# A change to a kernel

A Trainium2 kernel in raw Bass. Each change is traced through the code before it is run; then its result is given, and at the end why.

## The inputs

From the reference program:

~~~python
D_MODEL = 1024
BATCH = 1
SEQ = 256
DEPTH = 1
HEAD_DIM = 64
NSA_HEADS = D_MODEL // (2 * HEAD_DIM)
NSA_KV_GROUPS = max(1, NSA_HEADS // 4)
NSA_HPG = NSA_HEADS // NSA_KV_GROUPS
NSA_CMP_LEN = 32
NSA_CMP_STRIDE = 16
NSA_CMP_HID = 128
NSA_SEL_BLOCK = 64
NSA_SEL_TOP = 16
NSA_WINDOW = 512
NSA_Q_CHUNK = 64
MOBA_HEADS = D_MODEL // (2 * HEAD_DIM)
MOBA_BLOCK = 256
MOBA_TOP = 3
MOBA_Q_CHUNK = 32
N_EXPERTS = 32
TOP_K = 4
D_FF = 1024
SWIGLU_LIMIT = 7.0
SWIGLU_ALPHA = 1.702
MOE_BLOCK = 128
EPS = 1e-6
NEG = -1e30
FORCE_SCORE = 1e4
NSA_W = NSA_HEADS * HEAD_DIM
NSA_KV_W = NSA_KV_GROUPS * HEAD_DIM
MOBA_W = MOBA_HEADS * HEAD_DIM
MIX_W = NSA_W + MOBA_W
IN_WIDTHS = (NSA_W, NSA_KV_W, NSA_KV_W, NSA_KV_W, NSA_KV_W, NSA_KV_W, NSA_KV_W,
             3 * NSA_HEADS, MOBA_W, MOBA_W, MOBA_W)
IN_W = sum(IN_WIDTHS)
_gather_blocks = jax.vmap(jax.vmap(lambda blocks, idx: blocks[idx]))
DEPTH_2 = 2
N_META = 16
N_MIXERS = 2
SB_HEADS = 16
Q_BLOCK = 128
LRU_BLOCKS = 8
def setup_inputs(seed=0):
    out = dict(first_inputs(seed))
    for name, value in second_inputs(seed + 1).items():
        if name != "x":
            out[name + "_2"] = value
    return out
def setup_inputs(seed=0):
    import zlib
    import numpy as np
    out = dict(_drawn_inputs(seed))
    spreads = {}
    factors = {'ada_b': 2.932,
     'ln1_g': 8.0,
     'ln2_g': 4.435,
     'nsa_q_gain': 8.0,
     'nsa_k_gain': 8.0,
     'nsa_cmp_pos': 3.545,
     'moba_q_gain': 8.0,
     'moba_k_gain': 8.0,
     'router_b': 3.46,
     'exp_b1': 8.0,
     'exp_b2': 42.502,
     'norm_mix_2': 3.074,
     'lru_conv_b_2': 49.584,
     'lru_b_rg_2': 200.0,
     'lru_b_ig_2': 163.539,
     'norm_final_2': 23.533,
     'norm_mlp_2': 6.531}
    for name, (base, spread) in spreads.items():
        noise = np.random.default_rng([zlib.crc32(name.encode()), seed]).standard_normal(out[name].shape)
        drawn = base * np.exp(spread * noise) if base else spread * noise
        out[name] = jnp.asarray(drawn.astype(out[name].dtype))
    for name, factor in factors.items():
        out[name] = (out[name] * factor).astype(out[name].dtype)
    return out
~~~

## The kernel

This version passes the check below. Parts that the changes do not touch are left out, as marked.

~~~python
from contextlib import ExitStack
import numpy as np
import concourse.bass as bass
from concourse import mybir
F32 = mybir.dt.float32
BF16 = mybir.dt.bfloat16
I32 = mybir.dt.int32
ALU = mybir.AluOpType
ACT = mybir.ActivationFunctionType
AX = mybir.AxisListType
ds = bass.ds
P = 128
# ... lines 13 to 17 left out
DH = 64
# ... lines 19 to 28 left out
RING = 4
# ... lines 30 to 32 left out
IN_W = 2840
Z_KC, Z_VC, Z_KS, Z_VS, Z_KW, Z_VW, Z_G, Z_QM, Z_KM, Z_VM = 512, 640, 768, 896, 1024, 1152, 1280, 1304, 1816, 2328
# ... lines 35 to 43 stand in the diff
           + [("lin", 0, c) for c in range(3)] + [("gates", 0, 0), ("lin", 0, 3)] + [("lout", 0, c) for c in range(2)]
           + [("up", 1, c) for c in range(8)] + [("down", 1, c) for c in range(8)])
B_QKV, B_WO, B_UP0, B_DOWN0, B_LIN, B_GATES, B_LIN3, B_LOUT, B_UP1, B_DOWN1 = 0, 6, 8, 16, 24, 27, 28, 29, 31, 39
DMAS_OF = {"wout": 4, "gates": 2, "mod": 2}
# ... lines 48 to 52 left out
PC_CONVB, PC_BRG, PC_BIG, PC_LAM, PC_NMIX, PC_NMLP, PC_NFIN, PC_GAIN, PC_POS = 128, 136, 144, 152, 160, 176, 192, 200, 204
# ... lines 54 to 62 left out
UNITS = 12
TOKEN_BANKS = (6, 7, 2, 3)
SCORES = 768
def slot_amounts(loads, first, amount):
    amount, out = list(amount), []
    for n, (kind, *_) in enumerate(loads):
        r = (first + n) % RING
        amount[r] += 16 * DMAS_OF.get(kind, 1)
        out.append((r, amount[r]))
    return out, amount
A_AT, A_AMOUNT = slot_amounts(A_LOADS, 0, [0] * RING)
B_AT, _ = slot_amounts(B_LOADS, A_N, [n + 16 * EXPERTS for n in A_AMOUNT])
def a_freed(n):
# ... lines 76 to 81 stand in the diff
    return ("w1_parts", p * 4 + (part + 1)) if part < 4 else ("w2_parts", p * 2 + (part - 3))
def b_freed(n):
    kind, layer, c = B_LOADS[n]
    if kind == "down" and c % 4 < 3:
        return "down_parts", 6 * layer + 3 * (c // 4) + c % 4 + 1
    if kind == "down":
        return "chunk_done", (N_DOWN0, N_DOWN1)[layer] + 4 * (c // 4 + 1)
    if kind == "gates":
        return "chunk_done", N_GATE + 16
    if kind == "lin" and c >= 2:
        return "chunk_done", N_GIN1 - 1 + 4 * (c - 1)
    first = {"qkv": N_QKV, "wo": N_WO, "lin": N_LIN, "lout": N_LOUT, "up": (N_UP0, N_UP1)[layer]}[kind]
# ... lines 94 to 101 left out
    def link(self, ins):
        ins.then_inc(self.sem, 1)
        self.n += 1
        self.eng.wait_ge(self.sem, self.base + self.n)
# ... lines 106 to 111 left out
        part = self.arena[:, self.at:self.at + words]
# ... lines 113 to 121 left out
class Memory:
    def __init__(self, nc, ctx):
        def sb(name, shape, dt=F32):
            return ctx.enter_context(nc.sbuf_tensor(name, shape, dt))
        self.ring = sb("ring", [P, RING, SLOT])
# ... lines 127 to 134 left out
        self.ones = sb("ones", [P, P])
# ... lines 136 to 149 left out
        self.cond = a.take(C)
        self.sig = a.take(C)
        self.condR = a.take(C, 32)
# ... lines 153 to 158 left out
        self.bias = a.take(4, SCORES)
# ... lines 160 to 174 left out
        self.hid = a.take(P)
        self.hid2 = a.take(P)
        self.hidT = a.take(P)
        self.cw2 = a.take(2, DH)
        self.kcn = a.take(2, DH)
        self.kcz = a.take(2, 16)
        self.cstat = a.take(8)
        self.cs = a.take(16, 16)
        self.ce = a.take(16, 16)
        self.cmx = a.take(4, 16)
        self.fac = a.take(3, 8)
        self.sums = a.take(3, 4)
# ... lines 187 to 192 stand in the diff
        self.sh_logit = a.take(EXPERTS)
        self.part = a.take(T)
# ... lines 195 to 234 left out
        self.index = a.take(EXPERTS)
# ... lines 236 to 275 left out
        self.lamc = a.take(4, C)
# ... lines 277 to 291 stand in the diff
logits_done top_ready gate_exp picked weights_ready ranks_done w_turned w_placed h2_turned h2_placed
# ... lines 293 to 296 left out
b_root b_rstd b_squared b_summed_up b_h_ready b_relu
# ... lines 298 to 304 stand in the diff
    def __init__(self, nc, ctx):
        self.sem = {name: ctx.enter_context(nc.semaphore(name)) for name in SEMAPHORES}
        self.loaded = [ctx.enter_context(nc.semaphore(f"loaded{s}")) for s in range(RING)]
# ... lines 308 to 312 left out
def program_sync(nc, sp, m, s, a):
    def slot(n):
        return m.ring[:, n, :]
    def source(kind, layer, c):
        if kind == "ada":
            src = a["ada_w"][0, 2 * P * c:2 * P * (c + 1), 2048 * layer:2048 * (layer + 1)]
            return [(slice(0, P), 4096, 2048, src.rearrange("(k p) n -> p k n", p=P))]
        if kind == "mod":
# ... lines 321 to 323 left out
        if kind == "in" and c < 2:
# ... lines 325 to 338 left out
        if kind == "down":
            half, group = c // 4, c % 4
# ... lines 341 to 367 left out
    for n, load_of in enumerate(A_LOADS):
# ... lines 369 to 378 left out
        elif n == RING - 1:
            small_parameters(1)
            for g, name in enumerate(GAINS):
                for h in range(2):
                    row = PC_GAIN - P + g
                    sp.dma_start(m.params[row:row + 1, 1, DH * h:DH * h + DH], a[name]).then_inc(s["p1_loaded"], 16)
# ... lines 385 to 392 left out
    def load_rest(j):
        expert, words = HELD[j]
        r = A_N % RING
        last = sp.value_load(m.lasts[0:1, expert - 1:expert], min_val=0, max_val=MAX_PASSES - 1)
        wait_for(pass_freed(last, 0))
        src = a["exp_w1"][0, expert, 0:2 * P, :].rearrange("(p k) n -> p (k n)", p=P)
        sp.dma_start(m.ring[:, r, words:SLOT], src[:, words:SLOT]).then_inc(s.rest_loaded, 16)
    def load_part(part, expert):
        if part < 4:
            r = (A_N + part) % RING
            src = a["exp_w1"][0, ds(expert, 1), 2 * P * part:2 * P * (part + 1), :]
            sp.dma_start(m.ring[:, r, :], src.rearrange("e (p k) n -> p (e k n)", p=P)).then_inc(s.loaded[r], 16)
# ... lines 405 to 408 left out
    for part in range(PASS_LOADS):
# ... lines 410 to 422 left out
        last = sp.value_load(m.lasts[0:1, ds(expert - 1, 1)], min_val=0, max_val=MAX_PASSES - 1)
        for part in range(from_part, PASS_LOADS):
# ... lines 425 to 441 left out
def program_gpsimd(nc, pool, m, s, a):
    g = nc.gpsimd
    chain = Chain(pool, s["pool_chain"])
    link = chain.link
    link(g.memset(m.ident[:], 0.0))
    link(g.affine_select(out=m.ident[:], in_=m.ident[:], pattern=[[-1, P]], compare_op=ALU.not_equal,
                         fill=1.0, base=0, channel_multiplier=1))
# ... lines 449 to 456 left out
    link(g.affine_select(out=m.dist[:, 0:P], in_=m.dist[:, 0:P], pattern=[[-1, P]], compare_op=ALU.is_ge,
                         fill=FAR, base=0, channel_multiplier=1))
    link(g.affine_select(out=m.dist[:, P:384], in_=m.dist[:, P:384], pattern=[[-1, 2 * P]],
                         compare_op=ALU.is_ge, fill=FAR, base=P, channel_multiplier=1))
    link(g.iota(m.cdist, pattern=[[P, 2], [-16, 16]], base=-15, channel_multiplier=1,
                allow_small_or_imprecise_dtypes=True))
    link(g.tensor_scalar(m.cdist, m.cdist, -0.5, None, ALU.add))
    link(g.affine_select(out=m.cdist, in_=m.cdist, pattern=[[P, 2], [-16, 16]], compare_op=ALU.is_ge,
                         fill=FAR, base=-31, channel_multiplier=1))
    link(g.memset(m.cmask, 1.0))
    link(g.affine_select(out=m.cmask, in_=m.cmask, pattern=[[P, 2], [0, 8], [-16, 16]],
                         compare_op=ALU.is_ge, fill=0.0, base=-31, channel_multiplier=1))
# ... lines 469 to 500 left out
    for u in range(UNITS):
        if u == 8:
            pool.wait_ge(s["heads_normed"], 5)
            pool.wait_ge(s["mod_ready"], 3)
# ... lines 505 to 518 left out
    link(g.affine_select(out=m.upper, in_=m.upper, pattern=[[1, P]], compare_op=ALU.is_gt, fill=0.0,
                         base=0, channel_multiplier=-1))
    link(g.iota(m.slots.rearrange("p (d n) -> p d n", d=2), pattern=[[0, 2], [1, CAP]], base=1,
                channel_multiplier=0, allow_small_or_imprecise_dtypes=True))
    link(g.iota(m.index, pattern=[[1, EXPERTS]], base=0, channel_multiplier=0,
                allow_small_or_imprecise_dtypes=True))
    link(g.iota(m.rowno, pattern=[[0, 1]], base=0, channel_multiplier=1,
                allow_small_or_imprecise_dtypes=True))
# ... lines 527 to 529 left out
        part = m.eye3[32 * q:32 * q + 32, :]
        link(g.affine_select(out=part, in_=part, pattern=[[-1, EXPERTS]], compare_op=ALU.is_equal,
                             fill=0.0, base=0, channel_multiplier=1))
# ... lines 533 to 540 left out
    for j, (expert, words) in enumerate(HELD):
        last = pool.value_load(m.lasts[0:1, expert - 1:expert], min_val=0, max_val=MAX_PASSES - 1)
# ... lines 543 to 553 left out
        put.then_inc(s.loaded[r], 16)
    pool.wait_ge(s["x2_ready"], C)
    link(g.memset(m.lower, -1.0))
    link(g.affine_select(out=m.lower, in_=m.lower, pattern=[[-1, P]], compare_op=ALU.is_ge, fill=0.0,
                         base=0, channel_multiplier=1))
    link(g.memset(m.mones, -1.0))
    link(g.memset(m.identb, 0.0))
    link(g.affine_select(out=m.identb, in_=m.identb, pattern=[[-1, P]], compare_op=ALU.not_equal,
                         fill=1.0, base=0, channel_multiplier=1))
    link(g.memset(m.bmask, 0.0))
    for at, n in ((0, TT), (TT, TT - P), (2 * TT - P, META)):
        part = m.bmask[:, at:at + n]
        link(g.affine_select(out=part, in_=part, pattern=[[1, n]], compare_op=ALU.is_gt, fill=NEG,
                             base=0, channel_multiplier=-1))
# ... lines 568 to 585 left out
def program_tensor(nc, pe, m, s, a):
    mm, turn = nc.tensor.matmul, nc.tensor.transpose
    ident = m.ident[:]
    bank = m.bank
    def a_slot(n):
        r, amount = A_AT[n]
        pe.wait_ge(s.loaded[r], amount)
        return m.ring[:, r, :]
    def b_slot(n):
        r, amount = B_AT[n]
        pe.wait_ge(s.loaded[r], amount)
# ... lines 597 to 615 left out
    def first_modulation(part):
        h, rows = part // 2, part % 2
        w = a_slot(A_LOADS.index(("mod", 0, part))).rearrange("p (n k f) -> p n k f", n=2, f=512)
        for k in range(4):
            for r in range(4):
                last = mm(bank(MOD_BANK[0])[32 * r:32 * r + 32, 256 * h:256 * h + 256], m.condR[:, 4 * rows + k, :],
                          w[:, r // 2, k, 256 * (r % 2):256 * (r % 2) + 256],
                          start=(rows == 0 and k == 0), stop=(rows == 1 and k == 3))
        last.then_inc(s["mod_parts"], 1)
    def turn_first_modulation(h):
        pe.wait_ge(s["mod_rows"], h + 1)
# ... lines 627 to 629 left out
        last.then_inc(s["mod_turned"], 1)
    def modulation_half(group, half):
        k, kk = half // 2, half % 2
        if group == 2 and half == 0:
            pe.wait_ge(s["mod_ready"], 3)
        w = a_slot(A_LOADS.index(("ada", group, k))).rearrange("p (k n) -> p k n", n=2048)
        for r in range(4):
            last = mm(bank(MOD_BANK[group])[32 * r:32 * r + 32, :], m.condR[:, half, :],
# ... lines 638 to 643 stand in the diff
            last = turn(bank(MOD_TURN_BANK[group])[:, P * q:P * q + P], m.modrow[:, P * q:P * q + P], ident)
        last.then_inc(s["mod_turned"], 1)
# ... lines 646 to 661 left out
    def project_half(v, wt, half, chunks):
        for k in chunks:
            if v == 0:
                pe.wait_ge(s["h_ready"], 4 * half + k + 1)
# ... lines 666 to 680 left out
    halves.append(a_slot(A_LOADS.index(("in", 0, 1))).rearrange("p (k n) -> p k n", n=D))
# ... lines 682 to 686 left out
    for v in range(4, 12):
        c, t = v // 2, v % 2
        w = IN_CHUNKS[c][1]
        if t == 0:
            wt = a_slot(A_LOADS.index(("in", 0, c)))[:, 0:8 * w].rearrange("p (k n) -> p k n", n=w)
        pe.wait_ge(s["z_copied"], v - 3)
        for k in range(C):
# ... lines 694 to 699 stand in the diff
                col = 256 * (i - i0) + P * t
                last = turn(bank(b)[:, col:col + P], m.z[:, t, at + P * i:at + P * i + P], ident)
# ... lines 702 to 733 left out
    for k in range(16):
        for v in range(2):
# ... lines 736 to 754 stand in the diff
        for i in range(4):
            at = 32 * (4 * t + i)
            last = mm(bank(1)[:, at:at + 32], m.qT[:, 0, i, P * t:P * t + P], m.kcz, start=True, stop=True)
    last.then_inc(s["cmp_scored"], 1)
# ... lines 759 to 781 left out
    def weigh(u):
# ... lines 783 to 793 left out
        for h in range(2):
            mm(out[rows[h], 0:T], m.z[:, 0, vals[h]:vals[h] + DH], pt[:, h, 0:T],
               start=(branch is None), stop=False)
        for h in range(2):
            last = mm(out[rows[h], P:T], m.z[:, 1, vals[h]:vals[h] + DH], pt[:, h, T:T + P],
                      start=False, stop=(branch != 0))
        last.then_inc(s["o_parts"], 1)
    def shift_terms():
        pe.wait_ge(s["maxed"], UNITS)
        pe.wait_ge(s["router_loaded"], 48)
        pe.wait_ge(s["sh_in_ready"], 1)
        mm(bank(1)[:, 0:EXPERTS], m.ones[0:1, :], m.rb[:], start=True, stop=False)
        mm(bank(1)[:, 0:EXPERTS], m.ones[:], m.sh_in, start=False, stop=True).then_inc(s["sh_made"], 1)
        pe.wait_ge(s["diag_ready"], 1)
        for h in range(2):
            last = mm(bank(3)[64 * h:64 * h + 64, :], m.ones[:, 0:64], m.diag[:, 4 * h:4 * h + 4, :], start=True,
# ... lines 810 to 812 left out
    pe.wait_ge(s["turned_dve"], 4)
# ... lines 814 to 833 stand in the diff
        if u >= 3:
            pe.wait_ge(s["flipped_dve"], u - 2)
            pe.wait_ge(s["flipped_act"], u - 2)
        if 2 <= u < UNITS + 2:
# ... lines 838 to 844 stand in the diff
            q, i, branch = unit_of(w_u)
# ... lines 846 to 849 left out
    def turn_tokens(c):
        pe.wait_ge(s["h_ready"], C + c + 1)
# ... lines 852 to 857 left out
    for n in range(C):
        if n % 4 == 0:
            w = a_slot(A_LOADS.index(("wout", 0, n // 4))).rearrange("p (k n) -> p k n", n=512)
# ... lines 861 to 887 left out
    pe.wait_ge(s["h_ready"], 2 * C)
    for c in range(4, C):
        last = logit_parts(c)
# ... lines 891 to 896 left out
        last = mm(bank(3)[:, EXPERTS * t:EXPERTS * t + EXPERTS], m.part[:, P * t:P * t + P], m.eye4, start=True,
                  stop=True)
# ... lines 899 to 954 left out
    def expert_pass(p, expert, first=False):
# ... lines 956 to 958 left out
        for part in range(2):
# ... lines 960 to 962 left out
        for kk in range(4):
            r = (A_N + kk) % RING
            pe.wait_ge(s.loaded[r], expert * 16 + (A_AMOUNT[r] + 16))
# ... lines 966 to 1026 left out
    def norm_sum(number):
        lo = first_token(number)
        pe.wait_ge(s["b_summed_up"], number + 1)
        mm(bank(7)[:, lo:TT], m.ones[:], m.sq[:, 0, lo:TT], start=True, stop=True).then_inc(s["norm_summed"], 1)
# ... lines 1031 to 1072 left out
        for part, (q0, at) in enumerate(((0, 0), (P, TT), (2 * P, 416))):
# ... lines 1074 to 1094 left out
    def mlp(layer, n_up, n_down, l_up, l_down, norm_number, relu_before):
# ... lines 1096 to 1100 left out
        for half in range(2):
            for group in range(4):
                w = b_slot(l_down + 4 * half + group)
                for q in range(4):
                    for k in range(C):
                        f = C * group + k
                        if half == 0 and q == 0:
                            pe.wait_ge(s["mlp_ready"], 32 * layer + f + 1)
# ... lines 1109 to 1127 left out
    def gate_input(n):
# ... lines 1129 to 1132 left out
        else:
            pe.wait_ge(s["r_ready"], C + n)
# ... lines 1135 to 1138 left out
    r, amount = B_AT[B_GATES]
    pe.wait_ge(s.loaded[r], amount)
    gates = m.ring[:, r, 0:2048].rearrange("p (g n j) -> p g n j", g=2, n=8)
    for g in range(2):
        for n in range(8):
            if g == 1:
                pe.wait_ge(s["r_ready"], n + 1)
            else:
                pe.wait_ge(s["u_ready"], n + 1)
# ... lines 1148 to 1152 left out
    pe.wait_ge(s["r_ready"], 16)
    w = b_slot(B_LOUT)
    for kh in range(2):
        for q in range(4):
            for k in range(4 * kh, 4 * kh + 4):
                if q == 0:
                    pe.wait_ge(s["lru_y"], k + 1)
# ... lines 1160 to 1172 left out
        last = mm(bank(4 + t)[:, 0:1], m.sq[:, C - 1, META + P * t:META + P * t + P], m.ones[:, 0:1], start=False,
                  stop=True)
    last.then_inc(s["norm_summed"], 1)
GELU_A, GELU_B = 0.044715, 0.7978845608028654
def program_scalar(nc, act, m, s, a):
    f = nc.scalar.activation
    bank = m.bank
    def copy(dst, src, name, scale=1.0):
        f(dst, src, ACT.Copy, scale=scale).then_inc(s[name], 1)
# ... lines 1182 to 1191 left out
    f(m.root[:, 0:T], bank(7)[:, 0:T], ACT.Sqrt, bias=m.eps[:], scale=1.0 / D).then_inc(s["root_ready"], 1)
    for v in range(12):
# ... lines 1194 to 1201 left out
        if t == 1 and c in HEAD_NORMS:
            _, heads, s0 = HEAD_NORMS[c]
            act.wait_ge(s["heads_ssq"], c + 1)
            f(m.hroot[:, :, s0:s0 + heads], m.ss[:, :, s0:s0 + heads], ACT.Sqrt, bias=m.eps[:],
              scale=1.0 / DH).then_inc(s["heads_root"], 1)
    act.wait_ge(s["z_copied"], 6)
    f(m.gates, m.z[:, :, Z_G:Z_G + 24], ACT.Sigmoid).then_inc(s["gates_ready"], 1)
    def queries(n, b, q, i0, gain):
        act.wait_ge(s["turned"], n + 1)
        f(m.qT[:, q, i0:i0 + 2, :], bank(b).rearrange("p (i t) -> p i t", i=2), ACT.Copy,
          scale=gain).then_inc(s["turned_act"], 1)
# ... lines 1213 to 1215 left out
    f(m.kA, bank(2).rearrange("p (b t) -> p b t", b=2), ACT.Copy,
      scale=m.prm[:, PC_GAIN + 1:PC_GAIN + 2]).then_inc(s["turned_act"], 1)
    queries(4, 0, 1, 0, m.gain8[:, 2:3])
    queries(6, 2, 1, 2, m.gain8[:, 2:3])
# ... lines 1220 to 1232 stand in the diff
            if branch != 0:
                o = i if q == 0 else 4 + i
                act.wait_ge(s["o_parts"], u - 3)
                copy(m.OT[:, o, :], bank(6)[:, 0:T], "o_copied")
        if u < UNITS:
# ... lines 1238 to 1241 left out
            for q, (at, n) in enumerate(((0, 256), (384, 256), (256, P), (640, P))):
                last = f(pr[:, at:at + n], sc[:, at:at + n], ACT.Exp, bias=m.nmax[:, u % 3, q:q + 1], scale=-1.0,
                         accum_out=m.sums[:, u % 3, q:q + 1])
            last.then_inc(s["exped"], 1)
        if 2 <= u < UNITS + 2:
# ... lines 1247 to 1265 left out
    f(m.root[:, 0:2], m.ps[:, 1:3, 0], ACT.Sqrt, bias=m.eps[:], scale=1.0 / D).then_inc(s["root_ready"], 1)
    place_tokens(1)
    act.wait_ge(s["top_ready"], 1)
    for t in range(2):
        f(m.ew[:, t, :], m.padded[:, t, 0:EXPERTS], ACT.Exp, bias=m.nbig[:, t:t + 1]).then_inc(s["gate_exp"], 1)
    nc.scalar.preload_act_table(ACT.Sigmoid)
    def expert_pass(p):
        act.wait_ge(s["g_ready"], p + 1)
        f(m.sg, m.g, ACT.Sigmoid, scale=1.702).then_inc(s["sg_ready"], 1)
# ... lines 1275 to 1291 left out
    def root(number):
        lo = first_token(number)
        act.wait_ge(s["norm_summed"], 3 + number)
        f(m.root[:, lo:TT], bank(7)[:, lo:TT], ACT.Sqrt, bias=m.eps[:], scale=1.0 / D).then_inc(s["b_root"], 1)
    for c in range(C):
        act.wait_ge(s["x2_ready"], c + 1)
        f(m.hn[:, c, :], m.xT[:, c, :], ACT.Copy,
          scale=m.prm[:, PC_NMIX + c:PC_NMIX + c + 1]).then_inc(s["b_h_ready"], 1)
    squares(0, "x2_ready", 0)
    root(0)
    def soft(i):
        act.wait_ge(s["b_clamped"], i + 1)
        f(m.za[:, i % 3], m.za[:, i % 3], ACT.Exp).then_inc(s["b_exp"], 1)
        act.wait_ge(s["b_exp"], i + 1)
        f(m.za[:, i % 3], m.za[:, i % 3], ACT.Ln, bias=m.ones[:, 0:1]).then_inc(s["b_ln"], 1)
# ... lines 1307 to 1309 left out
    for i in range(8):
# ... lines 1311 to 1314 left out
        f(m.w[:, i % 2], m.ps[:, q:q + 2, 0:432], ACT.Exp).then_inc(s["b_w"], 1)
# ... lines 1316 to 1319 left out
    def relu_squares(layer):
        lo = first_token(1 + 2 * layer)
        for n in range(32):
            act.wait_ge(s["b_relu"], 32 * layer + n + 1)
            f(m.mlp[:, n, lo:TT], m.relu[:, n % 8, lo:TT], ACT.Square).then_inc(s["mlp_ready"], 1)
# ... lines 1325 to 1334 stand in the diff
            f((m.r, m.ig)[g][:, n, :], bank((N_GATE + n) % 8)[:, 0:TT], ACT.Sigmoid,
# ... lines 1336 to 1344 stand in the diff
        half = slice(4 * h, 4 * h + 4)
        act.wait_ge(s["mult_in"], h + 1)
        f(m.th[:, half, :], m.th[:, half, :], ACT.Sqrt, scale=-1.0).then_inc(s["mult_root"], 1)
    def gate_square(chunks, count):
        act.wait_ge(s["chunk_dve"], 48 + count)
        f(m.g3[:, chunks, META:TT], m.gx[:, chunks, META:TT], ACT.Square).then_inc(s["gate_squared"], 1)
    def gate_tanh(chunks, count):
        act.wait_ge(s["gate_tanh_in"], count)
        f(m.g3[:, chunks, META:TT], m.g3[:, chunks, META:TT], ACT.Tanh,
          scale=GELU_A * GELU_B).then_inc(s["gate_tanh"], 1)
    gate_square(slice(0, 4), 4)
    gate_square(4, 5)
    gate_tanh(slice(0, 4), 1)
    gate_square(5, 6)
    gate_tanh(4, 2)
    gate_square(6, 7)
    gate_tanh(5, 3)
    gate_square(7, 8)
    gate_tanh(6, 4)
# ... lines 1364 to 1369 left out
    f(m.root[:, 0:2], m.ps[:, 4:6, 0], ACT.Sqrt, bias=m.eps[:], scale=1.0 / D).then_inc(s["b_root"], 1)
# ... lines 1371 to 1374 left out
def program_vector(nc, dve, m, s, a):
    v = nc.vector
    bank = m.bank
    chain = Chain(dve, s["dve_chain"])
    link = chain.link
# ... lines 1380 to 1388 left out
    v.tensor_copy(m.condR, m.cond.unsqueeze(2).to_broadcast([P, C, 32])).then_inc(s["cond_ready"], 1)
    def modulation_rows(group):
        dve.wait_ge(s["mod_parts"], 4 * group + 4)
        dve.wait_ge(s["mod_turned"], group + 1)
        v.tensor_copy(m.modrow, bank(MOD_BANK[group])).then_inc(s["mod_rows"], 1)
    def modulation(group):
        dve.wait_ge(s["mod_turned"], group + 2)
        src = bank(MOD_TURN_BANK[group]).rearrange("p (q r x) -> p r q x", q=4, r=4)[:, :, :, 0]
        dst = m.modT[:, 16 * group:16 * group + 16].rearrange("p (r q) -> p r q", r=4)
        bias = col(PC_ADAB + 16 * group, 16).rearrange("p (r q) -> p r q", r=4)
        v.tensor_tensor(dst, src, bias, ALU.add).then_inc(s["mod_ready"], 1)
        dve.wait_ge(s["mod_ready"], group + 2)
    def first_modulation(h):
        dve.wait_ge(s["mod_parts"], 2 * h + 2)
        cols = slice(256 * h, 256 * h + 256)
        v.tensor_copy(m.modrow[:, cols], bank(MOD_BANK[0])[:, cols]).then_inc(s["mod_rows"], 1)
        dve.wait_ge(s["mod_turned"], h + 1)
        src = bank(MOD_TURN_BANK[0])[:, cols].rearrange("p (q n r x) -> p n r q x", q=2, n=2, r=2)[:, :, :, :, 0]
        dst = m.modT[:, 0:16].rearrange("p (n h r q) -> p h n r q", n=2, h=2, r=2)[:, h]
        bias = col(PC_ADAB, 16).rearrange("p (n h r q) -> p h n r q", n=2, h=2, r=2)[:, h]
        v.tensor_tensor(dst, src, bias, ALU.add).then_inc(s["mod_ready"], 1)
        dve.wait_ge(s["mod_ready"], h + 1)
# ... lines 1411 to 1413 left out
        for c in range(4 * h, 4 * h + 4):
            v.tensor_scalar(m.hn[:, c, META:TT], m.hn[:, c, META:TT], m.affine[:, c:c + 1],
                            m.modT[:, M_SH1 + c:M_SH1 + c + 1], ALU.mult, ALU.add).then_inc(s["h_ready"], 1)
# ... lines 1417 to 1431 left out
    v.tensor_copy(m.prm[:, P:P + PARAM_ROWS[1]], bank(4)[:, P:P + PARAM_ROWS[1]]).then_inc(s["prm_ready"], 1)
# ... lines 1433 to 1438 stand in the diff
        zs, ss, rs = m.z[:, :, at:at + w], m.ss[:, :, s0:s0 + heads], m.hrstd[:, :, s0:s0 + heads]
        link(v.tensor_tensor(m.zsq[:, :, 0:w], zs, zs, ALU.mult))
        v.tensor_reduce(ss, m.zsq[:, :, 0:w].rearrange("p t (h d) -> p t h d", d=DH), AX.X,
# ... lines 1442 to 1444 left out
        for t in range(2):
            zt = m.z[:, t, at:at + w].rearrange("p (h d) -> p h d", d=DH)
# ... lines 1447 to 1452 stand in the diff
                    ALU.mult).then_inc(s["turned_dve"], 1)
# ... lines 1454 to 1471 left out
    dve.wait_ge(s["cmp_hidden"], 1)
# ... lines 1473 to 1494 stand in the diff
        last = v.tensor_scalar(m.kcz[rows, h, 0:15], bank(2)[rows, 256 + 32 * h:256 + 32 * h + 15],
                               m.prm[rows, PC_GAIN + 1:PC_GAIN + 2], None, ALU.mult)
    last.then_inc(s["cmp_kT"], 1)
    dve.wait_ge(s["cmp_scored"], 1)
    link(v.tensor_tensor(m.cs, bank(1)[:, 0:256].rearrange("p (a n) -> p a n", a=16),
# ... lines 1500 to 1507 stand in the diff
    gate = m.gates.rearrange("p t (h i j) -> p t i h j", h=2, i=4)
    link(v.tensor_tensor(m.cmx[:, 3, :].rearrange("p (t i h) -> p t i h", t=2, i=4),
                         m.cmx[:, 2, :].rearrange("p (t i h) -> p t i h", t=2, i=4), gate[:, :, :, :, 0], ALU.mult))
    link(v.tensor_tensor(m.ce, m.ce, m.cmask.rearrange("p a h n -> p (a h) n"), ALU.mult))
# ... lines 1512 to 1524 stand in the diff
            v.tensor_reduce(m.sh_in, m.rw_sh.rearrange("p c e -> p e c"), AX.X, ALU.add).then_inc(
                s["sh_in_ready"], 1)
        elif u == UNITS:
            modulation_rows(2)
        elif u == UNITS + 1:
            modulation(2)
            link(v.scalar_tensor_tensor(m.affine[:], m.modT[:, M_SC2:M_SC2 + C], 1.0, col(PC_LN2, C), ALU.add,
                                        ALU.mult))
        if u < UNITS:
# ... lines 1534 to 1538 left out
            sc, bias = m.scores[:, u % 2, :], m.bias[:, i, :]
            for q, (h, at, n) in enumerate(((0, 0, 256), (1, 0, 256), (0, 256, P), (1, 256, P))):
                cols = slice(384 * h + at, 384 * h + at + n)
                last = v.tensor_tensor_reduce(sc[:, cols], bank(b + h)[:, at:at + n], bias[:, cols], -1.0, LARGEST,
                                              ALU.add, ALU.min, m.nmax[:, u % 3, q:q + 1])
            last.then_inc(s["maxed"], 1)
        if 1 <= u <= UNITS:
# ... lines 1546 to 1573 left out
    for n in range(C):
# ... lines 1575 to 1583 left out
        v.tensor_scalar(m.hn[:, n, META:TT], xs, m.affine[:, n:n + 1], None, ALU.mult).then_inc(s["h_ready"], 1)
# ... lines 1585 to 1591 left out
        last = v.scalar_tensor_tensor(m.padded[:, t, 0:EXPERTS], bank(3)[:, EXPERTS * t:EXPERTS * t + EXPERTS],
                                      m.rstd[:, t:t + 1], m.sh_logit, ALU.mult, ALU.add)
    link(last)
    for t in range(2):
        last = v.max(m.top8[:, t, :], m.padded[:, t, 0:EXPERTS])
# ... lines 1597 to 1599 left out
        last = v.match_replace(m.marked[:, t, :], m.repl[:, t, :], m.padded[:, t, :], 3e38)
# ... lines 1601 to 1652 left out
    v.tensor_reduce(m.column[:, 1:2], code, AX.X, ALU.add).then_inc(s["planned"], 1)
    for c in range(1, CHUNKS):
        last = v.tensor_scalar(m.key[:, :, EXPERTS * c:EXPERTS * (c + 1)], m.key[:, :, 0:EXPERTS], -float(CAP * c),
                               None, ALU.add)
# ... lines 1657 to 1662 left out
        last = v.tensor_scalar(m.wtile[:, t, 0:EXPERTS], m.ew[:, t, :], m.gsum[:, t:t + 1], None, ALU.mult)
# ... lines 1664 to 1765 left out
    def mlp(layer, number, n_up, n_down, done, gain):
        lo = first_token(number)
        token_scale(number)
        for n in range(32):
            dve.wait_ge(s["chunk_done"], n_up + n + 1)
            if 32 * layer + n >= 8:
                dve.wait_ge(s["mlp_ready"], 32 * layer + n - 7)
            v.scalar_tensor_tensor(m.relu[:, n % 8, lo:TT], bank(n % 8)[:, lo:TT], 0.0, m.rstd[:, lo:TT], ALU.max,
                                   ALU.mult).then_inc(s["b_relu"], 1)
        residual(n_down, done, gain, lo)
# ... lines 1776 to 1784 stand in the diff
    def gate_input(n):
# ... lines 1786 to 1788 left out
    for c in range(C):
# ... lines 1790 to 1799 left out
        last.then_inc(s["u_ready"], 1)
    gate_input(0)
    for c in range(C):
        dve.wait_ge(s["r_ready"], c + 1)
        v.tensor_scalar(m.la[:, c, :], m.r[:, c, :], m.lamc[:, 3, c:c + 1], None, ALU.mult).then_inc(s["a_in"], 1)
    first, second = slice(0, 4), slice(4, 8)
    def entered(h, half):
# ... lines 1807 to 1813 stand in the diff
        dve.wait_ge(s["mult_root"], h + 1)
# ... lines 1815 to 1817 left out
    def cubed(chunks, count):
        x, x3 = m.gx[:, chunks, META:TT], m.g3[:, chunks, META:TT]
        dve.wait_ge(s["gate_squared"], count)
        v.scalar_tensor_tensor(x3, x3, 1.0 / GELU_A, x, ALU.add, ALU.mult).then_inc(s["gate_tanh_in"], 1)
    def gelu(chunks, count):
        dve.wait_ge(s["gate_tanh"], count)
        x, x3 = m.gx[:, chunks, META:TT], m.g3[:, chunks, META:TT]
        link(v.scalar_tensor_tensor(x3, x3, 1.0, x, ALU.add, ALU.mult))
    def gated(chunks, number):
        hs = m.hs[:, chunks, META:TT]
        v.scalar_tensor_tensor(hs, hs, 0.5, m.g3[:, chunks, META:TT], ALU.mult, ALU.mult).then_inc(s["lru_y"], number)
# ... lines 1829 to 1900 left out
def kernel(**inputs):
# ... lines 1902 to 1905 left out
    for name in INPUTS:
        value = np.ascontiguousarray(inputs[name])
        arrays[f"in_{name}"] = value
        aps[name] = nc.dram_tensor(f"in_{name}", value.shape, mybir.dt.from_np(value.dtype),
                                   kind="ExternalInput").ap()
# ... lines 1911 to 1914 left out
~~~

## The check

Each version is built for the chip and then run in the instruction-level simulator with its race detector on. The run must end, and the outputs must be finite and agree with the reference within bounds. A version can fail by a data race, a semaphore race, a deadlock, NaN or inf, wrong values, a read of memory that it has not written, or a refusal by the build. The simulator fills memory that was never written with NaN and refuses most reads of bytes that still belong to an earlier tile.

## Change 1, to the kernel above

~~~diff
--- before.py
+++ after.py
@@ -35,9 +35,10 @@
 HEAD_NORMS = {0: (0, 8, 0), 1: (Z_KS, 2, 8), 2: (Z_KW, 2, 10), 3: (Z_QM, 8, 12), 4: (Z_KM, 8, 20)}
 HEAD_STATS = 28
 A_LOADS = ([("mod", 0, 0), ("mod", 0, 1), ("in", 0, 0), ("mod", 0, 2), ("mod", 0, 3)]
-           + [("in", 0, c) for c in range(1, 6)] + [("cmp", 0, 0)]
-           + [("ada", group, k) for group in (1, 2) for k in range(4)] + [("wout", 0, h) for h in range(2)])
+           + [("in", 0, 1), ("in", 0, 2), ("ada", 1, 0), ("ada", 1, 1), ("in", 0, 3), ("ada", 1, 2), ("in", 0, 4),
+              ("ada", 1, 3), ("in", 0, 5), ("cmp", 0, 0)] + [("ada", 2, k) for k in range(4)] + [("wout", 0, h) for h in range(2)])
 A_CMP, A_N = A_LOADS.index(("cmp", 0, 0)), len(A_LOADS)
+LATE_PARTS = (0, 1, 4, 7)
 MOD_BANK, MOD_TURN_BANK = (6, 7, 7), (5, 7, 7)
 B_LOADS = ([("qkv", 0, c) for c in range(6)] + [("wo", 0, c) for c in range(2)]
            + [("up", 0, c) for c in range(8)] + [("down", 0, c) for c in range(8)]
@@ -76,6 +77,8 @@
     kind, layer, c = A_LOADS[n]
     if (kind, c) == ("in", 0):
         return "in_first", 1
+    if (kind, layer) == ("ada", 1):
+        return "mod_added", c + 1
     return {"mod": ("mod_parts", c + 1), "ada": ("mod_parts", 4 * layer + c + 1), "in": ("z_done", 2 * (c + 1)),
             "cmp": ("cmp_hidden", 1), "wout": ("wout_done", 4 * (c + 1))}[kind]
 def pass_freed(p, part):
@@ -187,6 +190,7 @@
         self.nmax = a.take(3, 4)
         self.OT = a.take(C, T)
         early_all = a.at
+        self.modacc = self.OT.rearrange("p c t -> p (c t)")
         a = Area(arena, ARENA - 864)
         self.eye4 = a.take(EXPERTS)
         self.sh_in = a.take(EXPERTS)
@@ -277,15 +281,17 @@
         self.out_tok = Area(arena).take(2, D)
     def bank(self, b):
         return self.ps[:, b, :]
+CMP_DVE = ("tanh_in", "gelu", "hidT", "kroot_in", "k_ready", "exp_in", "probs")
+CMP_ACT = ("tanh", "kroot", "exp")
 SEMAPHORES = """
 c_loaded x_loaded p0_loaded p1_loaded router_loaded bias_loaded
 ident_ready consts_ready pool_chain dve_chain act_chain dve_chain2
 prm_turned prm_ready sig_ready cond_ready x_turned x_placed squared norm_summed root_ready
-mod_parts mod_rows mod_turned mod_ready h_ready
+mod_parts mod_added mod_rows mod_turned mod_ready h_ready
 z_done in_first z_copied doubled heads_ssq heads_root heads_normed gates_ready
 turned turned_act turned_dve
-cmp_hidden cmp_tanh_in cmp_tanh cmp_gelu cmp_hidT_done cmp_hidT cmp_kv_done cmp_kroot_in cmp_kroot
-cmp_k_ready cmp_kT_done cmp_kT cmp_scored cmp_exp_in cmp_exp cmp_probs
+cmp_hidden cmp_dve cmp_act cmp_hidT_done cmp_kv_done
+cmp_kT_done cmp_kT cmp_scored
 scored  maxed exped factored scaled flipped flipped_dve flipped_act o_parts o_copied
 diag_ready sh_in_ready sh_made sh_read
 wout_done x1_ready x1_squared x1_summed parts_done part_ready
@@ -298,7 +304,7 @@
 chunk_done down_parts chunk_dve v_turned v_placed b_consts
 b_scored b_clamped b_exp b_ln b_sp b_summed b_w b_o_done b_o_copied
 mlp_ready
-gate_squared gate_tanh_in gate_tanh u_ready r_ready lam_in lam_out a_in a_exp mult_in mult_root lru_y
+gate_squared gate_tanh_in gate_tanh u_ready r_ready a_in a_exp mult_in mult_root lru_y
 final_turned out_ready_dve out_ready_act out_stored
 """.split()
 class Signals:
@@ -638,6 +644,12 @@
                       w[:, kk, 512 * r:512 * r + 512], start=(half == 0), stop=(half == 7))
         if kk == 1:
             last.then_inc(s["mod_parts"], 1)
+    def modulation_sum(group):
+        pe.wait_ge(s["mod_added"], 4)
+        for r in range(4):
+            last = mm(bank(MOD_BANK[group])[32 * r:32 * r + 32, :], m.ones[:, 0:32], m.modacc[:, 512 * r:512 * r + 512],
+                      start=True, stop=True)
+        last.then_inc(s["mod_parts"], 4)
     def turn_modulation(group):
         pe.wait_ge(s["mod_rows"], group + 2)
         for q in range(4):
@@ -694,6 +706,10 @@
             last = mm(bank(v % 4)[:, 0:w], m.hn[:, k, META + P * t:META + P * t + P], wt[:, k, :],
                       start=(k == 0), stop=(k == C - 1))
         last.then_inc(s["z_done"], 1)
+        if v == 9:
+            modulation_sum(1)
+        elif v == 10:
+            turn_modulation(1)
     def turned_pairs(b, at, i0):
         for i in (i0, i0 + 1):
             for t in range(2):
@@ -736,19 +752,19 @@
             last = mm(bank(1)[64 * v:64 * v + 64, 0:P], m.blk[:, v, k, :], w[:, v, k, :],
                       start=(k == 0), stop=(k == 15))
     last.then_inc(s["cmp_hidden"], 1)
-    modulation_half(1, 0)
-    modulation_half(1, 1)
-    pe.wait_ge(s["cmp_gelu"], 1)
+    modulation_half(2, 0)
+    modulation_half(2, 1)
+    pe.wait_ge(s["cmp_dve"], CMP_DVE.index("gelu") + 1)
     turn(bank(1)[:, 128:256], m.hid[:], ident).then_inc(s["cmp_hidT_done"], 1)
-    pe.wait_ge(s["cmp_hidT"], 1)
+    pe.wait_ge(s["cmp_dve"], CMP_DVE.index("hidT") + 1)
     pe.wait_ge(s["router_loaded"], 48)
     for v in range(2):
         last = mm(bank(2)[0:64, 64 * v:64 * v + 64], m.hidT[:, 64 * v:64 * v + 64], m.cw2[:, v, :],
                   start=True, stop=True)
     last.then_inc(s["cmp_kv_done"], 1)
-    modulation_half(1, 2)
-    modulation_half(1, 3)
-    pe.wait_ge(s["cmp_k_ready"], 1)
+    modulation_half(2, 2)
+    modulation_half(2, 3)
+    pe.wait_ge(s["cmp_dve"], CMP_DVE.index("k_ready") + 1)
     turn(bank(2)[:, 256:320], m.kcn[0:64, :, :], ident[0:64, 0:64]).then_inc(s["cmp_kT_done"], 1)
     pe.wait_ge(s["cmp_kT"], 1)
     for t in range(2):
@@ -814,20 +830,13 @@
     for u in range(UNITS + 3):
         if u < UNITS:
             if u == 0:
-                pe.wait_ge(s["cmp_exp_in"], 1)
+                pe.wait_ge(s["cmp_dve"], CMP_DVE.index("exp_in") + 1)
             if u >= 2:
                 pe.wait_ge(s["maxed"], u - 1)
             score(u)
-        if u == 0:
-            modulation_half(1, 4)
-            modulation_half(1, 5)
-        elif u < 3:
-            modulation_half(1, 5 + u)
-        elif u == 3:
-            turn_modulation(1)
-        elif u < UNITS:
-            modulation_half(2, u - 4)
-        elif u == UNITS:
+        if u in LATE_PARTS:
+            modulation_half(2, 4 + LATE_PARTS.index(u))
+        elif u == UNITS - 1:
             turn_modulation(2)
         if u == UNITS + 2:
             shift_terms()
@@ -838,7 +847,7 @@
             f = u - 2
             pe.wait_ge(s["scaled"], 2 * (f + 1))
             if f == 0:
-                pe.wait_ge(s["cmp_probs"], 1)
+                pe.wait_ge(s["cmp_dve"], CMP_DVE.index("probs") + 1)
             flip(f)
         if u >= 3:
             w_u = u - 3
@@ -1220,13 +1229,13 @@
     act.wait_ge(s["turned"], 9)
     f(m.kM[:, 2:4, :], bank(0).rearrange("p (i t) -> p i t", i=2), ACT.Copy,
       scale=m.prm[:, PC_GAIN + 3:PC_GAIN + 4]).then_inc(s["turned_act"], 1)
-    act.wait_ge(s["cmp_tanh_in"], 1)
-    f(m.hid2, m.hid2, ACT.Tanh, scale=GELU_B).then_inc(s["cmp_tanh"], 1)
-    act.wait_ge(s["cmp_kroot_in"], 1)
+    act.wait_ge(s["cmp_dve"], CMP_DVE.index("tanh_in") + 1)
+    f(m.hid2, m.hid2, ACT.Tanh, scale=GELU_B).then_inc(s["cmp_act"], 1)
+    act.wait_ge(s["cmp_dve"], CMP_DVE.index("kroot_in") + 1)
     f(m.cstat[0:64, 1:2], m.cstat[0:64, 0:1], ACT.Sqrt, bias=m.eps[0:64, :],
-      scale=1.0 / DH).then_inc(s["cmp_kroot"], 1)
-    act.wait_ge(s["cmp_exp_in"], 1)
-    f(m.ce, m.cs, ACT.Exp).then_inc(s["cmp_exp"], 1)
+      scale=1.0 / DH).then_inc(s["cmp_act"], 1)
+    act.wait_ge(s["cmp_dve"], CMP_DVE.index("exp_in") + 1)
+    f(m.ce, m.cs, ACT.Exp).then_inc(s["cmp_act"], 1)
     for u in range(UNITS + 4):
         if u >= 4:
             q, i, branch = unit_of(u - 4)
@@ -1325,10 +1334,10 @@
     relu_squares(0)
     squares(2, "chunk_dve", 32)
     root(2)
-    act.wait_ge(s["lam_in"], 1)
+    act.wait_ge(s["a_in"], 1)
     f(m.lamc[:, 0, :], m.lamc[:, 0, :], ACT.Exp, scale=-1.0).then_inc(s["act_chain"], 1)
     act.wait_ge(s["act_chain"], 1)
-    f(m.lamc[:, 0, :], m.lamc[:, 0, :], ACT.Ln, bias=m.ones[:, 0:1]).then_inc(s["lam_out"], 1)
+    f(m.lamc[:, 0, :], m.lamc[:, 0, :], ACT.Ln, bias=m.ones[:, 0:1]).then_inc(s["a_exp"], 1)
     for g in range(2):
         for n in range(C):
             act.wait_ge(s["chunk_done"], N_GATE + 8 * g + n + 1)
@@ -1336,9 +1345,9 @@
               bias=m.prm[:, (PC_BRG, PC_BIG)[g] + n:(PC_BRG, PC_BIG)[g] + n + 1]).then_inc(s["r_ready"], 1)
     for h in range(2):
         half = slice(4 * h, 4 * h + 4)
-        act.wait_ge(s["a_in"], 4 * h + 4)
+        act.wait_ge(s["a_in"], 1 + 4 * h + 4)
         f(m.am[:, half, :], m.la[:, half, :], ACT.Exp).then_inc(s["a_exp"], 1)
-        act.wait_ge(s["a_exp"], 3 * h + 1)
+        act.wait_ge(s["a_exp"], 1 + 3 * h + 1)
         f(m.r[:, half, :], m.am[:, half, :], ACT.Square).then_inc(s["a_exp"], 1)
         f(m.th[:, half, :], m.la[:, half, :], ACT.Tanh).then_inc(s["a_exp"], 1)
     for h in range(2):
@@ -1433,6 +1442,20 @@
     v.tensor_copy(m.xT[:, :, 0:META], bank(4)[:, 0:P].rearrange("p (c t) -> p c t", c=C))
     dve.wait_ge(s["prm_ready"], 3)
     v.tensor_scalar(m.gain8, col(PC_GAIN, 4), DH ** -0.5, None, ALU.mult).then_inc(s["cond_ready"], 1)
+    def add_modulation(part):
+        r, amount = A_AT[A_LOADS.index(("ada", 1, part))]
+        dve.wait_ge(s.loaded[r], amount)
+        w = m.ring[:, r, :].rearrange("p (k n) -> p k n", n=2048)
+        for k in range(2):
+            cond = m.condR[:, 2 * part + k, 0:1]
+            if part == 0 and k == 0:
+                last = v.tensor_scalar(m.modacc, w[:, k, :], cond, None, ALU.mult)
+            else:
+                last = v.scalar_tensor_tensor(m.modacc, w[:, k, :], cond, m.modacc, ALU.mult, ALU.add)
+            if k == 0:
+                link(last)
+        last.then_inc(s["mod_added"], 1)
+        dve.wait_ge(s["mod_added"], part + 1)
     for c, (at, heads, s0) in HEAD_NORMS.items():
         w = DH * heads
         dve.wait_ge(s["z_copied"], 2 * c + 2)
@@ -1447,6 +1470,12 @@
             last = v.tensor_tensor(zt, zt, m.hrstd[:, t, s0:s0 + heads].unsqueeze(2).to_broadcast([P, heads, DH]),
                                    ALU.mult)
         last.then_inc(s["heads_normed"], 1)
+        for part in {0: (0, 1), 2: (2,), 3: (3,)}.get(c, ()):
+            add_modulation(part)
+        if c == 3:
+            modulation_rows(1)
+        elif c == 4:
+            modulation(1)
     dve.wait_ge(s["cond_ready"], 2)
     dve.wait_ge(s["turned"], 2)
     v.tensor_scalar(m.qT[:, 0, 2:4, :], bank(1).rearrange("p (i t) -> p i t", i=2), m.gain8[:, 0:1], None,
@@ -1473,22 +1502,22 @@
     link(v.tensor_copy(m.hid, bank(1)[:, 0:P]))
     link(v.tensor_tensor(m.hid2, m.hid, m.hid, ALU.mult))
     link(v.tensor_scalar(m.hid2, m.hid2, GELU_A, 1.0, ALU.mult, ALU.add))
-    v.tensor_tensor(m.hid2, m.hid2, m.hid, ALU.mult).then_inc(s["cmp_tanh_in"], 1)
-    dve.wait_ge(s["cmp_tanh"], 1)
+    v.tensor_tensor(m.hid2, m.hid2, m.hid, ALU.mult).then_inc(s["cmp_dve"], 1)
+    dve.wait_ge(s["cmp_act"], CMP_ACT.index("tanh") + 1)
     link(v.scalar_tensor_tensor(m.hid2, m.hid2, 1.0, m.hid, ALU.add, ALU.mult))
-    v.tensor_scalar(m.hid, m.hid2, 0.5, None, ALU.mult).then_inc(s["cmp_gelu"], 1)
+    v.tensor_scalar(m.hid, m.hid2, 0.5, None, ALU.mult).then_inc(s["cmp_dve"], 1)
     dve.wait_ge(s["cmp_hidT_done"], 1)
-    v.tensor_copy(m.hidT, bank(1)[:, P:2 * P]).then_inc(s["cmp_hidT"], 1)
+    v.tensor_copy(m.hidT, bank(1)[:, P:2 * P]).then_inc(s["cmp_dve"], 1)
     dve.wait_ge(s["cmp_kv_done"], 1)
     link(v.tensor_copy(m.vcz[0:15, 0, :], bank(2)[0:15, 64:128]))
     link(v.tensor_copy(m.vcz[32:47, 1, :], bank(2)[32:47, 64:128]))
     link(v.tensor_copy(m.kcn[0:64, 0, :], bank(2)[0:64, 0:64]))
     link(v.tensor_tensor(m.hid2[0:64, 0:64], m.kcn[0:64, 0, :], m.kcn[0:64, 0, :], ALU.mult))
-    v.tensor_reduce(m.cstat[0:64, 0:1], m.hid2[0:64, 0:64], AX.X, ALU.add).then_inc(s["cmp_kroot_in"], 1)
-    dve.wait_ge(s["cmp_kroot"], 1)
+    v.tensor_reduce(m.cstat[0:64, 0:1], m.hid2[0:64, 0:64], AX.X, ALU.add).then_inc(s["cmp_dve"], 1)
+    dve.wait_ge(s["cmp_act"], CMP_ACT.index("kroot") + 1)
     link(v.reciprocal(m.cstat[0:64, 2:3], m.cstat[0:64, 1:2]))
     link(v.tensor_scalar(m.kcn[0:64, 1, :], m.kcn[0:64, 0, :], m.cstat[0:64, 2:3], None, ALU.mult))
-    v.tensor_copy(m.kcn[0:64, 0, :], m.kcn[0:64, 1, :]).then_inc(s["cmp_k_ready"], 1)
+    v.tensor_copy(m.kcn[0:64, 0, :], m.kcn[0:64, 1, :]).then_inc(s["cmp_dve"], 1)
     dve.wait_ge(s["cmp_kT_done"], 1)
     for h in range(2):
         rows = slice(64 * h, 64 * h + 64)
@@ -1500,8 +1529,8 @@
                          m.cbias.rearrange("p a h n -> p (a h) n"), ALU.add))
     link(v.tensor_reduce(m.cmx[:, 0, :], m.cs, AX.X, ALU.max))
     v.tensor_tensor(m.cs, m.cs, m.cmx[:, 0, :].unsqueeze(2).to_broadcast([P, 16, 16]),
-                    ALU.subtract).then_inc(s["cmp_exp_in"], 1)
-    dve.wait_ge(s["cmp_exp"], 1)
+                    ALU.subtract).then_inc(s["cmp_dve"], 1)
+    dve.wait_ge(s["cmp_act"], CMP_ACT.index("exp") + 1)
     link(v.tensor_reduce(m.cmx[:, 1, :], m.ce, AX.X, ALU.add))
     link(v.reciprocal(m.cmx[:, 2, :], m.cmx[:, 1, :]))
     dve.wait_ge(s["gates_ready"], 1)
@@ -1512,13 +1541,9 @@
     v.tensor_tensor(m.cpz.rearrange("p a (x n) -> p a x n", n=32)[:, :, 0:2, 0:15],
                     m.ce.rearrange("p (a h) n -> p a h n", h=2)[:, :, :, 0:15],
                     m.cmx[:, 3, :].rearrange("p (a h) -> p a h", h=2).unsqueeze(3).to_broadcast([P, 8, 2, 15]),
-                    ALU.mult).then_inc(s["cmp_probs"], 1)
+                    ALU.mult).then_inc(s["cmp_dve"], 1)
     for u in range(UNITS + 2):
-        if u == 3:
-            modulation_rows(1)
-        elif u == 4:
-            modulation(1)
-        elif u == 5:
+        if u == 5:
             dve.wait_ge(s["router_loaded"], 48)
             link(v.tensor_tensor(m.rw_sh, m.rw[:],
                                  m.modT[:, M_SH2:M_SH2 + C].unsqueeze(2).to_broadcast([P, C, EXPERTS]), ALU.mult))
@@ -1776,9 +1801,9 @@
     mlp(0, 1, N_UP0, N_DOWN0, 32, PC_NMIX + C)
     lam = col(PC_LAM, C)
     link(v.tensor_scalar(m.lamc[:, 1, :], lam, -1.0, 0.0, ALU.mult, ALU.max))
-    v.scalar_tensor_tensor(m.lamc[:, 0, :], lam, -1.0, lam, ALU.mult, ALU.max).then_inc(s["lam_in"], 1)
+    v.scalar_tensor_tensor(m.lamc[:, 0, :], lam, -1.0, lam, ALU.mult, ALU.max).then_inc(s["a_in"], 1)
     link(v.memset(m.rec[:, :, 0:3], 0.0))
-    dve.wait_ge(s["lam_out"], 1)
+    dve.wait_ge(s["a_exp"], 1)
     link(v.tensor_tensor(m.lamc[:, 2, :], m.lamc[:, 0, :], m.lamc[:, 1, :], ALU.add))
     link(v.tensor_scalar(m.lamc[:, 3, :], m.lamc[:, 2, :], -8.0, None, ALU.mult))
     token_scale(2)
@@ -1807,7 +1832,7 @@
         dve.wait_ge(s["r_ready"], 12 + 4 * h)
         link(v.tensor_tensor(m.ig[:, half, :], m.ig[:, half, :], m.u[:, half, :], ALU.mult))
     def complement(h, half):
-        dve.wait_ge(s["a_exp"], 3 * h + 3)
+        dve.wait_ge(s["a_exp"], 1 + 3 * h + 3)
         v.scalar_tensor_tensor(m.th[:, half, :], m.r[:, half, :], 1.0, m.th[:, half, :], ALU.add,
                                ALU.mult).then_inc(s["mult_in"], 1)
     def weighted(h, half):
~~~

### Trace

**Step 1, the hunks in order.**
- `A_LOADS`: the group 1 `ada` loads go between the `in` loads; new `LATE_PARTS`.
- `a_freed`: `("ada", 1)` slots are released by `mod_added`.
- Memory: `modacc` is a flat view of `OT`, 8 × 256 = 2048 words.
- Semaphores: ten `cmp_*` become `cmp_dve` and `cmp_act`; `lam_in`, `lam_out` fold into `a_in`, `a_exp`; `mod_added` is new.
- PE: `modulation_sum` (bank 7) after v = 9, `turn_modulation(1)` after v = 10; group 2 halves 0 to 3 sit among the compression matmuls, halves 4 to 7 at u = 0, 1, 4, 7; `turn_modulation(2)` moves from u = 12 to u = 11.
- ACT: waits and increments renamed, a_in/a_exp offset by 1.
- DVE: `add_modulation`, `modulation_rows(1)` and `modulation(1)` inside the head-norm loop; renamed waits; the u = 3 and u = 4 branches of the unit loop go.

**Step 2, ring order.** The indices are 0 mod0, 1 mod1, 2 in0, 3 mod2, 4 mod3, 5 in1, 6 in2, 7 ada1.0, 8 ada1.1, 9 in3, 10 ada1.2, 11 in4, 12 ada1.3, 13 in5, 14 cmp, 15–18 ada2, 19–20 wout. `A_N` stays 21, and wout keeps slots 3 and 0, so the totals in `A_AMOUNT` stand.

If load n waits for the release of n − 4, then:
- load 9 needs z_done 4 and load 10 needs z_done 6;
- load 11 needs mod_added 1, 12 needs mod_added 2, 14 needs mod_added 3;
- load 13 needs z_done 8, 15 needs z_done 10, 16 needs mod_added 4, 17 needs z_done 12;
- load 18 needs cmp_hidden, 19 needs mod_parts 9, 20 needs mod_parts 10.

Does any of these wait on itself? DVE takes parts 0 and 1 after c = 0; loads 7 and 8 need only mod_parts 3 and 4. Part 2 follows c = 2 (z_copied 6), and load 10 needs z_done 6. Part 3 follows c = 3, and load 12 needs only mod_added 2. No cycle here. Any extra SP work tied to an index in lines 369 to 378 and 385 to 392 is left out.

**Step 3, slot reuse and loaded counts.** Slot 3 counts 32, 48, 64, 80, 144. DVE waits for 48 at load 7; the increment to 64 is issued only after mod_added 1, which fires on the last DVE read. The `k == 0` read was already waited on by `link(last)`. Neither an overwrite nor an early match is possible.

**Step 4, add_modulation arithmetic and operands.** `ada` is placed as `"(k p) n -> p k n"`, so `w[:, k, :]` pairs with cond chunk 2·part + k: 0, 1 for part 0, 6, 7 for part 3. `m.condR[:, 2 * part + k, 0:1]` is a [P, 1] scalar, legal on DVE. Is condR ordered before this DVE read? The DVE `cond_ready` wait comes later, but `first_modulation` waited on `mod_parts`, from matmuls that consumed condR; PE's own wait is in a left-out part. Writes of `modacc` follow each other through `link` or `mod_added`. `modulation_sum` waits for mod_added 4 and gives each 32-row strip the partition sum, as condR repeated over 32 columns did.

`OT` is next written by ACT after `o_parts`, which PE raises later than its modacc matmuls. Whether an earlier tenant shares OT's words depends on left-out layout lines.

**Step 5, group 1 counts and bank 7.** Four first parts give mod_parts 4; `modulation_sum` adds 4, making 8, which `modulation_rows(1)` awaits along with mod_turned 2. That sets mod_rows 3, awaited by `turn_modulation(1)`, giving mod_turned 3; `modulation(1)` waits for 3 and sets mod_ready 3. Group 2's half 0 waits for mod_ready 3 before writing bank 7. The bank passes hand to hand.

Does the DVE wait for PE stall the loop? DVE blocks after c = 3 until PE's v = 9, which needs load 11 (mod_added 1) and z_copied 6. ACT blocks on heads_ssq 5 only after its v = 9 copy. PE's v = 10 and 11 need z_copied 7 and 8. All are available.

**Step 6, merged semaphores.** `CMP_DVE` lists tanh_in 1, gelu 2, hidT 3, kroot_in 4, k_ready 5, exp_in 6, probs 7; the DVE code increments in that order, and only DVE increments it. `cmp_act` gives tanh 1, kroot 2, exp 3, from ACT only. For `a_in`, lam takes 1 and chunks bring 5 and 9, matching `1 + 4 * h + 4`. For `a_exp`, Ln takes 1, each half 3: waits 2 and 5 for Exp, 4 and 7 in `complement`. These agree.

**Step 7, group 2 on PE and DVE.** Halves 0 to 3 give mod_parts 10; u = 1 gives 11; u = 7 (half 7) gives 12. `turn_modulation(2)` is now under `elif u == UNITS - 1`, i.e. u = 11, and begins with `pe.wait_ge(s["mod_rows"], group + 2)`, value 4. Who makes mod_rows 4? Only DVE's `modulation_rows(2)`, still under `elif u == UNITS:`, at the top of DVE iteration 12. The two no longer share an iteration number.

So can DVE reach iteration 12 while PE stands in iteration 11 at that wait? PE has issued `score(11)` beforehand, so DVE's maximum for unit 11 is served. The exp of unit 10 needs ACT iteration 10, which needs o_parts 7 at the latest (PE u = 9); that is served too.

**Step 8, the flips.** In PE iteration u the order is score, the modulation branch, and further down `f = u - 2`, `pe.wait_ge(s["scaled"], 2 * (f + 1))`, `flip(f)`. At u = 11, `flip(9)` stands after the blocked wait; PE has issued flips 0 to 8 only.

PE also waits `flipped_dve >= u - 2` before weighing unit u − 3, so every unit needs a DVE evacuation of its flip. Those lines (1546 to 1573) are left out. The DVE loop is `range(UNITS + 2)`, u = 0 to 13, and unit 11 must be evacuated by iteration 13. With one unit per iteration the lag is at most two, so iteration 11 handles unit 9 or a later one. A larger lag would need evacuation after the loop.

With lag two: DVE iteration 11 waits for flip(9); PE waits for mod_rows 4 before issuing flip(9); DVE supplies mod_rows 4 only in iteration 12. Each waits for the other. A smaller lag needs a still later flip.

The former placement: PE at u = 12 had already issued flip(9) in its iteration 11, so DVE could finish iteration 11 and reach its iteration 12. Moving one side by one iteration closed the cycle.

**Step 9, could another engine break it?** ACT's iteration 11 also takes part in flip evacuation, and Pool only scales. Neither increments mod_rows; the printed increments are all DVE's. No other instruction can release PE. Tensor instructions after a blocked wait in its stream cannot supply flip(9): the Trainium skill says matmuls start and complete in program order, with only weight loads pulled ahead.

**Step 10, weighing.** The accumulation, the aliasing and the merged counts hold on the printed lines. The cycle between `turn_modulation(2)` at PE u = 11 and `modulation_rows(2)` at DVE u = 12 would occur on every schedule; it rests on the unseen evacuation lines only for their lag, which the loop length bounds. Possible arena overlap under `OT` ranks below it, with nothing printed to support it. The forecast is a hang in the late unit loop.

Verdict before the run: it deadlocks (chance of passing: 10 in 100).

### Result

The version deadlocked.

~~~text
DeadlockException: Deadlock detected!
simulate(): machine quiescent with 25 timeline(s) still parked — deadlock:
  core 0 I-135: parked on SemWait { wait: SyncWait { sync_type: semaphore, id: 155, ant_name: Some("o_copied"), wait_mode: sem_ge_imm, wait_value: Some(8), wait_reg: None }, receive_overhead_ns: 0 }
  core 0 I-1373: parked on SemWait { wait: SyncWait { sync_type: semaphore, id: 151, ant_name: Some("flipped"), wait_mode: sem_ge_imm, wait_value: Some(20), wait_reg: None }, receive_overhead_ns: 4 }
  core 0 I-2164: parked on SemWait { wait: SyncWait { sync_type: semaphore, id: 151, ant_name: Some("flipped"), wait_mode: sem_ge_imm, wait_value: Some(19), wait_reg: None }, receive_overhead_ns: 11 }
  core 0 I-3756: parked on SemWait { wait: SyncWait { sync_type: semaphore, id: 123, ant_name: Some("mod_rows"), wait_mode: sem_ge_imm, wait_value: Some(4), wait_reg: None }, receive_overhead_ns: 29 }
  core 0 I-912: parked on SemWait { wait: SyncWait { sync_type: semaphore, id: 149, ant_name: Some("factored"), wait_mode: sem_ge_imm, wait_value: Some(12), wait_reg: None }, receive_overhead_ns: 35 }
[cut]
~~~

## Trying a fix

Step 8 found this. I-3756 parked on `mod_rows` 4 is `turn_modulation(2)`. The waits for `flipped` 19 and 20 need `flip(9)`, confirming lag two. Moving the copy into DVE iteration 11, before that wait, supplies the count and keeps the earlier turn.

~~~diff
--- before.py
+++ after.py
@@ -1550,5 +1550,5 @@
             v.tensor_reduce(m.sh_in, m.rw_sh.rearrange("p c e -> p e c"), AX.X, ALU.add).then_inc(
                 s["sh_in_ready"], 1)
-        elif u == UNITS:
+        elif u == UNITS - 1:
             modulation_rows(2)
         elif u == UNITS + 1:
~~~

At the top of iteration 11 DVE needs only `mod_parts` 12, complete at PE's u = 7, and `mod_turned` 3, long since given. It then raises `mod_rows` to 4 before waiting for flip 9. `modulation(2)` stays at iteration 13, after the turn. No count or space changes. The remaining risk is a race that the hang hid, chiefly over the words of `OT`; likely small. Chance of passing: 82 in 100.

The patched version passed the check.

The run confirms that copying in DVE iteration 11 ends the hang, and no race over the words of `OT`, which the hang might have hidden, appeared; the patched version was not run on a chip. The patch cures the fault and gives up no part of the change. "Confirming lag two" rests on left-out lines for how `flip` counts, so likely only. PE's branch could instead return to `elif u == UNITS:`, which gives up the earlier turn.

## Why change 1 failed

A wait may stand ahead of other work in one engine's stream only if the other engine can reach the matching increment without that work. The rule comes from the code. Before the change both calls stood at iteration `UNITS`, so PE had issued all of its earlier iteration before it waited. A chip would hang too; the Trainium skill's page on debugging hangs lists unsatisfiable semaphore waits as a cause.

The trace in hindsight. The forecast was right, and by the reported cause. Steps 7 and 8 decided it and hold.

Recounted: indices 0 to 20, slot 3 at 32, 48, 64, 80, 144, `mod_parts` 10, 11, 12, and the `cmp_dve`, `a_in` and `a_exp` values all agree.

Step 8's lag of two rested on left-out lines, with the loop length as bound; the parked `flipped` waits now support it. Step 9's "Pool only scales" was a guess from left-out lines. The doubt in step 4 about earlier tenants of `OT` is settled for the simulator by the patched version, which keeps `modacc` there; nothing follows for a chip.

To carry over. When a handshake inside software-pipelined loops on two engines is moved by an iteration on one side, list what each engine still issues after its wait in that iteration, and check that the other engine's increment does not stand behind any of it.
